# A change to a kernel

A Trainium2 kernel in Tile. Each change is traced through the code before it is run; then its result is given, and at the end why.

## The inputs

From the reference program:

~~~python
D_MODEL = 1024
BATCH = 1
SEQ = 1024
DEPTH = 1
N_META = 16
SSM_WIDTH = D_MODEL // 2
SSM_GROUP = 16
SSM_GROUPS = SSM_WIDTH // SSM_GROUP
SSM_STATE = 64
MLSTM_WIDTH = D_MODEL // 2
MLSTM_HEADS = 4
MLSTM_HEAD_DIM = MLSTM_WIDTH // MLSTM_HEADS
MLSTM_CHUNK = 64
QK_CONV = 4
FFN_DIM = 2816
FFN_CONV = 3
NORM_EPS = 1e-6
PAD_LOG_INPUT_GATE = -1e4
IN_WIDTHS = (SSM_WIDTH, MLSTM_WIDTH, MLSTM_WIDTH, MLSTM_WIDTH, MLSTM_WIDTH, MLSTM_HEADS, MLSTM_HEADS, D_MODEL, D_MODEL)
IN_SPLITS = tuple(int(s) for s in np.cumsum(IN_WIDTHS)[:-1])
N_IN = int(sum(IN_WIDTHS))
HEAD_DIM = 64
D_MIX = D_MODEL
RWKV_WIDTH = D_MIX // 2
ATTN_WIDTH = D_MIX - RWKV_WIDTH
RWKV_HEADS = RWKV_WIDTH // HEAD_DIM
ATTN_HEADS = ATTN_WIDTH // HEAD_DIM
W_LORA = max(32, int(round(1.8 * RWKV_WIDTH ** 0.5 / 32)) * 32)
A_LORA = max(32, int(round(1.8 * RWKV_WIDTH ** 0.5 / 32)) * 32)
G_LORA = max(32, int(round(0.6 * RWKV_WIDTH ** 0.8 / 32)) * 32)
ATTN_COLS = 3 * ATTN_WIDTH
def setup_inputs(seed=0):
    out = dict(first_inputs(seed))
    for name, value in second_inputs(seed + 1).items():
        if name != "x":
            out[name + "_2"] = value
    return out
def setup_inputs(seed=0):
    import zlib
    import numpy as np
    out = dict(_drawn_inputs(seed))
    spreads = {}
    factors = {}
    for name, (base, spread) in spreads.items():
        noise = np.random.default_rng([zlib.crc32(name.encode()), seed]).standard_normal(out[name].shape)
        drawn = base * np.exp(spread * noise) if base else spread * noise
        out[name] = jnp.asarray(drawn.astype(out[name].dtype))
    for name, factor in factors.items():
        out[name] = (out[name] * factor).astype(out[name].dtype)
    return out
~~~

## The kernel

This version passes the check below. Parts that the changes do not touch are left out, as marked.

~~~python
import math
from contextlib import ExitStack, contextmanager
import concourse.bass as bass
import concourse.tile as tile
from concourse import mybir
from concourse._compat import with_exitstack
F32 = mybir.dt.float32
F32R = mybir.dt.float32r
I32 = mybir.dt.int32
AF = mybir.ActivationFunctionType
ALU = mybir.AluOpType
AX = mybir.AxisListType
PSUM = bass.MemoryType.PSUM
DRAM = bass.MemoryType.DRAM
P = 128
D = 1024
KD = 8
NM = 16
T1 = 1040
T2 = 1024
# ... lines 21 to 29 left out
NT = 256
NC = NT // 32
SLOT = 1056
NMM = 3
# ... lines 34 to 43 stand in the diff
        self.const = ctx.enter_context(tc.tile_pool(name="const", bufs=1))
        self.glob = ctx.enter_context(tc.tile_pool(name="glob", bufs=1))
        self.tags = {"XHa": (self.glob, 4), "XHb": (self.glob, 4), "XLa": (self.glob, 4), "XLb": (self.glob, 4), "R": (self.glob, 1), "T": (self.glob, 3)}
        self.wp = ctx.enter_context(tc.tile_pool(name="wp", bufs=2))
        for t in ("wraw", "whi", "wlo"):
            self.tags[t] = (self.wp, 2)
        self.dr = ctx.enter_context(tc.tile_pool(name="dr", bufs=1, space=DRAM))
        self.n, self.sm, self.nsq = 0, None, 2
        self.turn = {"XH": 1, "XL": 1}
    def nm(self, s):
        self.n += 1
        return f"{s}_{self.n}"
    @contextmanager
    def region(self, name, **tags):
        pool = lambda n, b: self.tc.tile_pool(name=n, bufs=b, reuse_waits="tile")
        with pool(name, 1) as p, pool(name + "s", 2) as q, pool(name + "c", 1) as c:
            old = dict(self.tags), self.sm, self.const
            self.sm, self.const = q, c
# ... lines 62 to 67 stand in the diff
    def bank(self, shape, use):
        tag = self.use.get(use, use)
        return self.pp.tile(shape, F32, tag=tag, name=self.nm("p" + use), bufs=NMM if tag == "m" else 1)
    def slot(self, shape, dtype=F32, name="s", tag="S"):
        if tag in self.turn:
            self.turn[tag] ^= 1
            tag += "ab"[self.turn[tag]]
        pool, n = self.tags[tag]
        return pool.tile(shape, dtype, tag=tag, name=self.nm(name), bufs=n)
    def pack(self, sizes, name="pk", tag="S"):
        t = self.slot([P, SLOT], name=name, tag=tag)
        res, o = [], 0
        for n in sizes:
            res.append(t[:, o:o + n])
# ... lines 82 to 84 left out
    def cst(self, shape, dtype=F32, name="c"):
        n = self.nm(name)
        return self.const.tile(shape, dtype, tag=n, name=n)
    def small(self, shape, dtype=F32, tag="t", bufs=None):
        return self.sm.tile(shape, dtype, tag=tag, name=self.nm(tag), bufs=bufs)
    def mm_ps(self, shape):
        return self.bank(shape, "m")
    def q_ps(self, shape):
        if "q" in self.use:
            return self.bank(shape, "q")
        self.nq += 1
        return self.bank(shape, f"x{self.nq % (8 - NMM)}")
    def dram(self, shape, name="d"):
        n = self.nm(name)
        return self.dr.tile(shape, F32, tag=n, name=n)
    def dump(self, name, ap, view=None):
        if name in self.dbg:
            o = self.dbg[name]
            self.nc.sync.dma_start(out=view(o) if view else o, in_=ap)
    def dma(self, out, in_):
        self.nc.sync.dma_start(out=out, in_=in_)
    def tt(self, o, a, b, op, eng=None):
        (eng or self.nc.vector).tensor_tensor(out=o, in0=a, in1=b, op=op)
    def ts(self, o, a, s1, op0, s2=None, op1=None, eng=None):
        kw = {} if op1 is None else {"op1": op1}
        (eng or self.nc.vector).tensor_scalar(out=o, in0=a, scalar1=s1, scalar2=s2, op0=op0, **kw)
    def stt(self, o, a, s, b, op0, op1):
        self.nc.vector.scalar_tensor_tensor(out=o, in0=a, scalar=s, in1=b, op0=op0, op1=op1)
    def act(self, o, a, f, **kw):
        self.nc.scalar.activation(o, a, f, **kw)
    def split(self, src, shape, name="hl", hi_eng="act", tag=("XH", "XL")):
# ... lines 116 to 119 left out
    def split_to(self, hi, lo, src, hi_eng="act"):
        if hi_eng == "act":
            self.nc.scalar.copy(hi, src)
        else:
            self.ts(hi, src, 1.0, ALU.mult, eng=self.nc.gpsimd)
        self.tt(lo, src, hi.bitcast(F32), ALU.subtract)
    def weights(self, segs, gain=None):
        kt = max(k + s.shape[0] // P for s, k, _ in segs)
        m = max(c + s.shape[1] for s, _, c in segs)
        raw = self.wp.tile([P, kt, m], F32, tag="wraw", name=self.nm("wraw"))
# ... lines 130 to 137 left out
    def wcol(self, src, c0, m, gain=None):
# ... lines 139 to 141 left out
        nc.tensor.matmul(ps, a[0], b[0], start=start, stop=False, **kw)
        nc.tensor.matmul(ps, a[0], b[1], start=False, stop=False, **kw)
        nc.tensor.matmul(ps, a[1], b[0], start=False, stop=stop, **kw)
# ... lines 145 to 171 left out
    def more_constants(self):
        nc = self.nc
        self.mpos = self.cst([P, P], name="mpos")
        nc.gpsimd.memset(self.mpos, 0.0)
        nc.gpsimd.affine_select(out=self.mpos, in_=self.mpos, compare_op=ALU.is_ge, fill=-NEG, base=0,
                                pattern=[[1, P]], channel_multiplier=-1)
        self.identr = self.cst([P, P], F32R, name="identr")
        nc.vector.tensor_copy(self.identr, self.ident)
        wq, bq = self.par["w_qk_conv"].rearrange("p (t k) -> p t k", t=4), self.par["b_qk_conv"]
        self.wqk = self.cst([P, 32], name="wqk")
        self.bqk = self.cst([P, 8], name="bqk")
        w = self.wqk.rearrange("p (t k) -> p t k", t=4)
        for k0, s in ((0, 0.5), (4, 0.5 * 128.0 ** -0.5)):
            self.ts(w[:, :, k0:k0 + 4], wq[:, :, k0:k0 + 4], s, ALU.mult)
            self.ts(self.bqk[:, k0:k0 + 4], bq[:, k0:k0 + 4], s, ALU.mult)
    def params(self, specs):
# ... lines 188 to 193 left out
            st = self.wp.tile([P, P], F32, tag="wraw", name=self.nm("pst"))
# ... lines 195 to 209 left out
        for name, src, n in specs:
            if rows + n > P:
                flush()
            group.append((name, src, n))
# ... lines 214 to 221 left out
    def add_sums(self, ps, src, start, stop):
        n, bw = self.blocks(src.shape[1])
        for i in range(n):
            self.nc.tensor.matmul(ps[:bw, i:i + 1], src[:, i * bw:i * bw + bw], self.ones[:, 0:1],
# ... lines 226 to 228 left out
    def rstd(self, ps, w, n, out=None):
        nc = self.nc
        nb, bw = self.blocks(w)
        m, r, t = (self.small([P, 4], tag=f"rst{i}", bufs=2)[:bw, :nb] for i in range(3))
        self.ts(m, ps[:bw, :nb], 1.0 / n, ALU.mult, EPS, ALU.add)
        self.rsqrt_small(r, m, t)
        d = self.slot([P, 4, P], name="rdg", tag="T")[:bw, :nb, :bw]
        self.tt(d, self.ident[:bw, :bw].unsqueeze(1).to_broadcast([bw, nb, bw]), r.unsqueeze(2).to_broadcast([bw, nb, bw]),
                ALU.mult)
        res = self.q_ps([P, w])
        for i in range(nb):
            nc.tensor.matmul(res[:, i * bw:i * bw + bw], self.ones[:bw, :], d[:, i], start=True, stop=True)
        if out is not None:
            nc.scalar.copy(out, res)
        return res
    def square_acc(self, acc, src, j, a, b, scale=1.0):
        if j == 0:
            self.act(acc[:, a:b], src, AF.Square, scale=scale)
        else:
            sq = self.small([P, 512], tag="sq", bufs=self.nsq)[:, :b - a]
# ... lines 249 to 255 stand in the diff
        ps = self.sums_ps()
        self.add_sums(ps, acc[:, a:b], True, True)
        self.rstd(ps, b - a, n, out[:, a:b])
    def load_x(self):
        nc = self.nc
        self.xh = [self.slot([P, T1], F32R, "xh", "XH") for _ in range(KD)]
        self.xl = [self.slot([P, T1], F32R, "xl", "XL") for _ in range(KD)]
        acc = self.slot([P, T1], name="acc")
        nat = []
        for i, (a, b) in enumerate(TOK):
            t = self.slot([P, D], name="xn", tag="Y" if i < 8 else "U")
            src = self.I["meta_tokens"] if i == 0 else self.I["x"][0, a - NM:b - NM, :]
            self.dma(out=t[:b - a, :], in_=src)
            nat.append(t)
        for g in range(3):
            toks = TOK[3 * g:3 * g + 3]
            g0, g1 = toks[0][0], toks[-1][1]
            for k in range(KD):
                ps = self.q_ps([P, g1 - g0])
                for i, (a, b) in enumerate(toks):
# ... lines 276 to 279 left out
                self.tt(l, ps, h.bitcast(F32), ALU.subtract)
                if k == 0:
                    self.act(acc[:, g0:g1], ps, AF.Square)
                else:
                    sq = self.small([P, 512], tag="sq", bufs=self.nsq)[:, :g1 - g0]
                    self.act(sq, ps, AF.Square)
                    self.tt(acc[:, g0:g1], acc[:, g0:g1], sq, ALU.add, eng=nc.gpsimd)
        self.rs = self.slot([P, T1], name="rs", tag="R")
        for a, b in ((0, 416), (416, 832), (832, 1040)):
            self.rstd_chunk(self.rs, acc, a, b, D)
    def spill_x(self):
        self.dx = self.dram([KD, P, T1], "dx")
# ... lines 292 to 295 left out
    def exp_small(self, out, x, shape, tag="S"):
# ... lines 297 to 322 left out
        self.tt(a, ib, rhi.unsqueeze(2).to_broadcast(sh), ALU.mult, eng=g)
        self.tt(b, ib, rlo.unsqueeze(2).to_broadcast(sh), ALU.mult, eng=g)
        self.tt(t, a, b, ALU.add, eng=g)
# ... lines 326 to 329 left out
        self.tt(a, a, b, ALU.add, eng=g)
        self.ts(a, a, 3.1415925, ALU.min, -3.1415925, ALU.max, eng=g)
        self.act(sin, a, AF.Sin, scale=sgn[:, 0:1])
        self.stt(a, a, -1.0, a, ALU.mult, ALU.max)
        self.act(cos, a, AF.Sin, scale=-1.0, bias=self.hpi[:, 0:1])
    def ssm_params(self):
        nc, I, g = self.nc, self.I, self.nc.gpsimd
# ... lines 337 to 345 left out
        ps = self.q_ps([P, 2, G])
# ... lines 347 to 352 left out
        self.dma(out=dt, in_=I["ssm_log_dt"].to_broadcast([P, G]))
# ... lines 354 to 359 left out
        mg, ar, ars = (v9(t) for t in pk[0])
        ais, ain, _ = (v9(t) for t in pk[1])
# ... lines 362 to 401 left out
        b1, b2 = (g16(t) for t in self.pack([512, 512], "b12"))
# ... lines 403 to 408 left out
        self.tt(self.bb, b1, zrb, ALU.mult, eng=g)
        self.tt(bt, b2, zib, ALU.mult, eng=g)
        self.tt(self.bb, self.bb, bt, ALU.add, eng=g)
        self.tt(self.bb2, b2, zrb, ALU.mult, eng=g)
        self.tt(bt, b1, zib, ALU.mult, eng=g)
        self.tt(self.bb2, self.bb2, bt, ALU.subtract, eng=g)
# ... lines 415 to 491 left out
        self.dma(out=du, in_=us)
# ... lines 493 to 511 left out
        self.tt(sw, sw, sin, ALU.mult, eng=g)
        self.tt(z, z, sw, ALU.add, eng=g)
# ... lines 514 to 519 left out
        self.tt(sw, sw, sin, ALU.mult, eng=g)
# ... lines 521 to 531 left out
        self.dma(out=dy, in_=sw)
# ... lines 533 to 549 left out
        self.dma(out=dst[:, F0:], in_=t[:, F0:])
# ... lines 551 to 562 left out
        for _ in range(3):
# ... lines 564 to 570 left out
        ps = self.q_ps([P, 9, 2])
# ... lines 572 to 578 left out
        self.gt = self.small([P, 9, 8], tag="gt", bufs=1)
# ... lines 580 to 610 left out
        self.dma(out=bg, in_=self.I["b_gates"].to_broadcast([P, 8]))
# ... lines 612 to 629 left out
        ps = self.q_ps([P, 2, n])
# ... lines 631 to 664 left out
        self.dma(out=dm.rearrange("n h t -> (n h) t"), in_=mr)
# ... lines 666 to 671 left out
        self.act(floor, floor, AF.Exp, scale=-1.0)
# ... lines 673 to 689 left out
        self.act(th, c, AF.Tanh, scale=0.5 / s)
        self.stt(c, th, 1.0, c, ALU.add, ALU.mult)
        self.dma(out=dst, in_=c)
    def mlstm_head(self, h):
        nc, g = self.nc, self.g
        qT, kT = (self.slot([P, T1], name="qk", tag="U") for _ in range(2))
        self.dma(out=qT, in_=self.dq[0, h])
        self.dma(out=kT, in_=self.dq[1, h])
        mb = self.slot([P, T1], name="mb", tag="T")
        self.dma(out=mb[:, :16], in_=g["dm"][0:1, h, 0:16].to_broadcast([P, 16]))
        self.dma(out=mb[:, 16:].rearrange("p (n t) -> p n t", t=P),
                 in_=g["dm"][1:, h, :].unsqueeze(0).to_broadcast([P, 8, P]))
# ... lines 702 to 709 left out
        self.tt(qs, qs, qT, ALU.mult, eng=nc.gpsimd)
# ... lines 711 to 732 left out
        for i, (a, b) in enumerate(TOK):
# ... lines 734 to 739 left out
            sq = self.small([P, 512], tag="sq", bufs=self.nsq)
# ... lines 741 to 750 left out
        for q, (x0, x1) in enumerate(((0, 5), (5, 9))):
# ... lines 752 to 763 left out
        self.dma(out=to[:, F0:], in_=self.dq[2, h][:, F0:])
# ... lines 765 to 779 left out
    def ssm_glu(self, ya):
        yhl = [self.split(t, [P, T1], "yg") for t in ya]
        res = []
        for j in range(4):
            w = self.wcol(self.I["w_ssm_glu"][0], j * P, P)
            t = self.slot([P, T1], name="gl", tag="T")
            self.proj(w, yhl, CHF, lambda ci, a, b, ps: self.act(t[:, a:b], ps, AF.Tanh, scale=0.5))
            self.stt(t[:, F0:], t[:, F0:], 1.0, ya[j][:, F0:], ALU.add, ALU.mult)
            self.dump("ya2", t[:, F0:], lambda o: o[j][:, F0:])
            h, l = (self.slot([P, T1], F32R, "ya", t) for t in ("XH", "XL"))
            self.split_to(h[:, F0:], l[:, F0:], t[:, F0:])
            res.append((h, l))
        return res
    def merge_a(self, ya):
        res = []
        for j in range(KD):
            w = self.wcol(self.I["w_branch_ssm"][0], j * P, P)
            t = self.slot([P, T1], name="ma", tag="Y")
            self.dma(out=t[:, F0:], in_=self.dg[j][:, F0:])
            self.proj(w, ya, CHF, lambda ci, a, b, ps: self.stt(t[:, a:b], t[:, a:b], 1.0, ps, ALU.add, ALU.mult))
            res.append(t)
        return res
    def merge_b(self, ma, yb):
        res = []
        for j in range(KD):
            w = self.wcol(self.I["w_branch_mlstm"][0], j * P, P)
            t = self.slot([P, T1], name="mb", tag="U")
            self.dma(out=t[:, F0:], in_=self.dg[8 + j][:, F0:])
            h, l = self.slot([P, T1], F32R, "mh", "XH" if j < 4 else "XL"), self.slot([P, T1], F32R, "ml", "S")
            def sink(ci, a, b, ps):
                self.stt(t[:, a:b], t[:, a:b], 1.0, ps, ALU.add, ALU.mult)
                s = ma[j][:, a:b]
                self.tt(s, s, t[:, a:b], ALU.add, eng=self.nc.gpsimd)
                self.split_to(h[:, a:b], l[:, a:b], s)
            self.proj(w, yb, CHF, sink)
# ... lines 815 to 826 stand in the diff
                self.square_acc(acc, ps, j, a, b, 0.25)
# ... lines 828 to 833 stand in the diff
            for j in (KD - 2, KD - 1):
                def sink(ci, a, b, ps):
                    nc.scalar.copy(y[j][:, a:b], ps)
# ... lines 837 to 867 stand in the diff
        for r, i in ((r1, 0), (r2, 1)):
            self.dma(out=r, in_=src[:, c0:c0 + 2 * P].rearrange("(k i p) m -> i p k m", i=2, p=P)[i])
        a11, a21, a12, a22 = r1[:, :, :P], r1[:, :, P:], r2[:, :, :P], r2[:, :, P:]
# ... lines 871 to 873 left out
        for i, (s, a) in enumerate((("a11", a11), ("a12", a12))):
            w[s] = hi[:, 4 * i:4 * i + 4], lo[:, 4 * i:4 * i + 4]
            self.split_to(*w[s], a)
        def piece(a):
            h, l = self.slot([P, 4, P], F32R, "sh", "SH"), self.slot([P, 4, P], F32R, "sl", "SL")
            self.split_to(h, l, a)
            return h, l
        s1, s2 = (self.slot([P, 4, P], name="ss", tag="SS") for _ in range(2))
        self.tt(s1, a21, a22, ALU.add, eng=pool)
        self.tt(s2, s1, a11, ALU.subtract, eng=pool)
        w["s2"] = piece(s2)
        w["s1"] = piece(s1)
        self.tt(a21, a11, a21, ALU.subtract, eng=pool)
        w["s3"] = piece(a21)
# ... lines 888 to 894 stand in the diff
                acc[bank] = [self.bank([P, b - a], ("m", "x0", "m", "x1", "m", "x2", "x3", "x4")[self.bump() % 8]) for a, b in ch]
            for ps, (a, b) in zip(acc[bank], ch):
                for k in range(4):
                    h, l = fx.op[xn][k]
                    self.mm3(ps, (w[wn][0][:, k], w[wn][1][:, k]), (h[:, a:b], l[:, a:b]), start and k == 0, stop and k == 3, skip_group_check=True)
        def out(bank, i, half, add):
            for ps, (a, b) in zip(acc[bank], ch):
                d = dst[i][:, half * n + a:half * n + b]
# ... lines 903 to 906 left out
        prod("a", "a11", "x11", True, False)
        out("a", 0, 0, False)
        prod("b", "a12", "x21", True)
        out("b", 0, 0, True)
        prod("a", "s2", "t2", False, False)
        out("a", 0, 1, False)
        prod("c", "s1", "t1", True, False)
        out("c", 1, 1, False)
        prod("a", "s3", "t3", False, False)
        out("a", 1, 1, True)
        prod("c", "s4", "x22")
        out("c", 0, 1, True)
        prod("a", "a22", "t4")
# ... lines 920 to 923 left out
    def hidden(self, fx, w_gate, w_up, cw, cb, func):
        nc, n = self.nc, fx.n
        self.nb = 0
        res = self.dram([NF, P, T2], "dhid")
        off = 2 * n - T2
# ... lines 929 to 936 stand in the diff
                if z:
                    self.ts(g[:, :z], g[:, z:2 * z], 0.0, ALU.mult)
                self.ts(c[i], g[:, 2:], wc(2), ALU.mult, cb[:, f + i:f + i + 1], ALU.add)
# ... lines 940 to 947 stand in the diff
        return res
    def down(self, hid, w_down, y, last, each=None, after=None, between=None):
        nc = self.nc
        def load(f):
            g = self.slot([P, T2], name="hid", tag="T")
            self.dma(out=g, in_=hid[f])
            gh, gl, wh, wl = (self.slot(s, F32R, "dn", t) for s in ([P, T2], [P, KD, P]) for t in ("XH", "XL"))
            nc.scalar.copy(gh, g)
            self.tt(gl, g, gh.bitcast(F32), ALU.subtract, eng=nc.gpsimd)
            raw = self.wp.tile([P, KD, P], F32, tag="wraw", name=self.nm("wd")) if f % 2 else self.slot([P, KD, P], name="wd", tag="RW")
            self.dma(out=raw, in_=w_down[f * P:f * P + P, :].rearrange("f (k m) -> f k m", m=P))
            self.split_to(wh, wl, raw)
            return (gh, gl), (wh, wl)
        for f in range(0, NF, 2):
            fs = [load(f), load(f + 1)]
            end = f == NF - 2
            for a, b in last if end else CH2:
                for j in range(KD):
                    ps = self.mm_ps([P, b - a])
                    for i, (g, w) in enumerate(fs):
# ... lines 968 to 975 left out
                    after(a, b)
            if between:
# ... lines 978 to 988 stand in the diff
            if a == 0 and j < KD - 1:
                self.square_acc(acc, y[j][:, a:b], j, a, b)
                return
            if a not in tot:
                tot[a] = self.sums_ps()
                if a == 0:
                    self.add_sums(tot[a], acc[:, a:b], True, False)
            self.square_sum(tot[a], y[j][:, a:b], a > 0 and j == 0, j == KD - 1)
        self.down(hid, I["w_ffn_down"][0], y, CH2, each)
        rp = [self.rstd(tot[a], b - a, D) for a, b in CH2]
        self.rs = self.slot([P, T2], name="rs", tag="R")
        self.xh, self.xl = [], []
        for i, (a, b) in enumerate(CH2):
            tot = self.sums_ps()
            for j in range(KD):
                if j % 2 == 0:
                    x1 = self.slot([P, 2, b - a], name="x1", tag="XE")
                    self.dma(out=x1, in_=self.dx1[j:j + 2, :, a:b].rearrange("j p t -> p j t"))
                if i == 0:
                    self.xh.append(self.slot([P, T2], F32R, "xh", "XH"))
                    self.xl.append(self.slot([P, T2], F32R, "xl", "XL"))
                h, l = self.xh[j][:, a:b], self.xl[j][:, a:b]
                t = y[j][:, a:b]
                self.stt(t, t, gp[:, j:j + 1], rp[i], ALU.mult, ALU.mult)
                self.tt(t, t, x1[:, j % 2], ALU.add, eng=nc.gpsimd)
                nc.scalar.copy(h, t)
                self.tt(l, t, h.bitcast(F32), ALU.subtract, eng=nc.gpsimd if j % 2 else None)
                self.square_sum(tot, t, j == 0, j == KD - 1)
                self.dma(out=self.dx2[j, :, a:b], in_=t)
            self.rstd(tot, b - a, D, self.rs[:, a:b])
        for j in range(KD):
            self.dump("x2", y[j], lambda o: o[j])
        self.x = list(zip(self.xh, self.xl))
    def scales(self):
        par = self.par
        hw = self.cst([P, 16], name="hw")
        self.ts(hw[:, :4], par["w0"], 0.5, ALU.mult)
        self.ts(hw[:, 4:8], par["a0"], 0.5, ALU.mult)
# ... lines 1027 to 1032 stand in the diff
        nc, g = self.nc, self.nc.gpsimd
        self.blk = self.cst([P, P], name="blk")
        g.memset(self.blk, 0.0)
        for h in (0, 64):
            g.memset(self.blk[h:h + 64, h:h + 64], 1.0)
        self.mk = self.cst([P, 2, 32], name="mk")
        for r in range(0, P, 32):
            nc.vector.tensor_copy(self.mk[r:r + 32, 1, :], self.triu[:32, :32])
            self.tt(self.mk[r:r + 32, 0, :], self.triu[:32, :32], self.ident[:32, :32], ALU.subtract)
            if r % 64:
                self.ts(self.mk[r:r + 32, 0, :], self.mk[r:r + 32, 0, :], 0.5, ALU.mult)
    def lora_weights(self):
        self.reset = self.small([P, NT], tag="reset", bufs=1)
# ... lines 1046 to 1048 left out
        for i, nme in enumerate(("w_lora_up_2", "a_lora_up_2")):
            raw = self.slot([96, 512], name="lr", tag="V")
# ... lines 1051 to 1053 left out
            self.tt(lw[64:96, i], raw[64:96], lw[64:96, i].bitcast(F32), ALU.subtract)
        self.lw = lw
    def out_gate(self):
        nc = self.nc
        self.dbon = self.dram([4, P, 2, T2], "dbon")
        raw = self.slot([96, 512], name="lr", tag="V")
        self.dma(out=raw, in_=self.I["g_lora_up_2"][0])
        lg = self.slot([96, 2, 512], F32R, "lg", "Y")
        self.split_to(lg[:, 0], lg[:, 1], raw)
        for a, b in CH2:
            raw = self.slot([96, 512], name="gr", tag="V")
            self.dma(out=raw, in_=self.dlora[64:, a:b])
            self.ts(raw, raw, 1.0, ALU.add)
            gd = self.slot([96, 2, 512], F32R, "gd", "Y")
# ... lines 1068 to 1089 left out
        self.dma(out=self.dlora[:P], in_=l1)
        l2 = self.shifted(1664, 32, self.mixl[:, 0:1])
        self.act(l2, l2, AF.Tanh, scale=0.5)
        self.dma(out=self.dlora[P:], in_=l2)
# ... lines 1094 to 1096 left out
        self.dma(out=raw, in_=self.dlora[:64, NT * part:NT * part + NT])
# ... lines 1098 to 1124 left out
    def rwkv_unit(self, g, part, sl):
        nc, v, pool, par = self.nc, self.nc.vector, self.nc.gpsimd, self.par
        u = 2 * part + g
        t0 = NT * part
        ch = lambda t: t.rearrange("p q (c t) -> p q c t", t=32)
        V, tw, cs, sq, rn = (self.slot([P, 2, NT], name="pr", tag="V") for _ in range(5))
# ... lines 1131 to 1136 left out
        src = self.drkv[:, 2 * g:2 * g + 2, :, t0:t0 + NT]
        for q, kk, R, col in pairs:
            self.dma(out=K[:, q], in_=src[1, q].rearrange("p (c t) -> p c t", t=32))
        for q, kk, R, col in pairs:
            self.dma(out=R, in_=src[0, q].rearrange("p (c t) -> p c t", t=32))
        self.dma(out=V, in_=src[2].rearrange("q p t -> p q t"))
        for q, kk, R, col in pairs:
# ... lines 1144 to 1153 left out
        W, WI = ch(tw), ch(cs)
        self.act(tw, cs, AF.Exp, scale=rate)
        self.act(cs, cs, AF.Exp, scale=-rate)
        for e in range(2):
            v.tensor_copy(wd[:, :, :, e], W[64 * e:64 * e + 64, :, :, 31])
        for q, kk, R, col in pairs:
            self.ts(kk, K[:, q], col("k_k"), ALU.mult)
            self.act(ch(sq)[:, q], kk, AF.Square)
        ps = self.q_ps([P, 2, NT])
        nc.tensor.matmul(ps, self.blk, sq, start=True, stop=True)
        self.ts(rn, ps, 1e-24, ALU.max)
        self.act(sq, rn, AF.Ln)
        self.act(sq, sq, AF.Exp, scale=-0.5)
        self.stt(rn, rn, -0.5, sq, ALU.mult, ALU.mult)
        self.tt(rn, rn, sq, ALU.mult, eng=pool)
        self.stt(rn, rn, 1.5, sq, ALU.add, ALU.mult)
        for q, kk, R, col in pairs:
            self.tt(kk, kk, ch(rn)[:, q], ALU.mult)
        x = ch(rn)
        for q, kk, R, col in pairs:
# ... lines 1174 to 1176 left out
        for q, kk, R, col in pairs:
            self.stt(x[:, q], R, col("r_k"), K[:, q], ALU.mult, ALU.mult)
        ps = self.q_ps([P, 2, NT])
        nc.tensor.matmul(ps, self.blk, rn, start=True, stop=True)
        self.tt(sq, ps, V, ALU.mult)
        self.dma(out=self.dbon[2 * g:2 * g + 2, :, 0, t0:t0 + NT].rearrange("q p t -> p q t"), in_=sq)
        LT = [self.slot([P, NC, 2, 32], name="LT", tag="XLb" if u % 3 == 2 else "Y") for _ in range(4)]
        flat = lambda t: t.rearrange("p c i t -> p c (i t)")
        for q, kk, R, col in pairs:
# ... lines 1186 to 1232 left out
    def rwkv_chain(self, g, part, unit):
# ... lines 1234 to 1236 left out
        for c in range(NC):
# ... lines 1238 to 1247 left out
            S = self.rwkv_state(g, cg)
# ... lines 1249 to 1295 left out
    def rwkv_out(self, g, part):
        nc, par, pool = self.nc, self.par, self.nc.gpsimd
# ... lines 1298 to 1301 left out
        self.dma(out=yn, in_=self.dyn[t0:t0 + NT, 2 * g:2 * g + 2, :].rearrange("(t p) q v -> p t q v", p=P))
# ... lines 1303 to 1307 left out
        sq = self.slot([P, n, 64], name="sq", tag="V")
# ... lines 1309 to 1312 left out
        self.tt(y, y, r.unsqueeze(2).to_broadcast([P, n, 64]), ALU.mult, eng=pool)
# ... lines 1314 to 1369 left out
        self.tt(b, b, self.sin.to_broadcast([P, 8, P]), ALU.mult, eng=self.nc.gpsimd)
# ... lines 1371 to 1445 left out
        self.dma(out=self.dmx[h].rearrange("r i t -> i r t"), in_=mh.bitcast(F32))
        self.dma(out=qm[64:66].bitcast(F32), in_=self.dmx[h].rearrange("r i t -> r (i t)"))
    def attn_values(self, j):
        vT = self.slot([P, T2], name="vT", tag="wraw")
        self.dma(out=vT, in_=self.dqkv[2, j])
# ... lines 1451 to 1456 left out
    def attn_sum(self, j, e, hd):
# ... lines 1458 to 1463 left out
        on, st = self.on
        for ch in range(2):
# ... lines 1466 to 1492 left out
        sq = self.slot([P, 8, 2, 64], name="sqa", tag="R")
        self.act(sq, on, AF.Square)
        nc.vector.tensor_reduce(out=ss, in_=sq, axis=AX.X, op=ALU.add)
        f, t = (self.small([P, 8, 2], tag=n, bufs=2) for n in ("af", "at"))
# ... lines 1497 to 1501 left out
        self.tt(on, on, f.unsqueeze(3).to_broadcast([P, 8, 2, 64]), ALU.mult, eng=pool)
        y = self.slot([P, T2], name="yat", tag="R")
        g = self.par["attn_norm_gain"][:, j:j + 1]
        for ch in range(2):
            pb = self.bank([P, 4, P], "a")
            for i in range(4):
                nc.tensor.transpose(pb[:, i], on[:, 4 * ch + i].rearrange("p e v -> p (e v)"), self.ident)
            self.act(y[:, 512 * ch:512 * ch + 512], pb.rearrange("p i t -> p (i t)"), AF.Copy, scale=g)
        self.dump("yattn", y, lambda o: o[j])
        self.dma(out=self.dy[4 + j], in_=y)
    def attn(self):
# ... lines 1513 to 1515 left out
        for i in range(len(heads) + 1):
            cur, nxt = nxt, self.attn_max(*heads[i], hd) if i < len(heads) else None
            if i == 0:
                for _ in nxt:
# ... lines 1520 to 1524 left out
            for _ in cur:
                for _ in range(2 if n % 2 else 1):
                    if mx:
                        next(mx, None)
                n += 1
            if mx:
# ... lines 1531 to 1538 stand in the diff
            self.dma(out=raw, in_=self.dy[j])
            ys.append(self.split(raw, [P, T2], "ys", tag=("V", "XH" if j < 4 else "XL")))
        acc = self.slot([P, T2], name="acc", tag="R")
        self.dx3 = self.dram([KD, P, T2], "dx3")
        x = []
        for j in range(KD):
            x.append(self.slot([P, T2], name="xr", tag="Y"))
            self.dma(out=x[j], in_=self.dx2[j])
        w = lambda j: self.wcol(self.I["w_out_2"][0], j * P, P)
        def sink(j, tot):
            def f(ci, a, b, ps):
                t = x[j][:, a:b]
                self.tt(t, t, ps, ALU.add)
                self.dma(out=self.dx3[j, :, a:b], in_=t)
                if tot is None:
                    self.square_acc(acc, t, j, a, b)
                else:
                    self.square_sum(tot, t, False, j == KD - 1)
# ... lines 1557 to 1580 stand in the diff
                for j in (f - 2, f - 1):
                    x3 = self.slot([P, T2], name="x3", tag="XE")
                    self.dma(out=x3, in_=self.dx3[j])
                    self.tt(y[j], y[j], x3, ALU.add, eng=nc.gpsimd)
        def after(a, b):
            for i in range(a // P, b // P):
                o = self.slot([P, D], name="o", tag="XE")
                ss, m, r, t = (self.small([P, 2], tag=f"fn{i}", bufs=2) for i in range(4))
                pss = []
                for h in range(2):
                    ps = self.q_ps([P, 4, P])
                    for k in range(4):
                        nc.tensor.transpose(ps[:, k, :], y[4 * h + k][:, i * P:i * P + P], self.ident)
                    pss.append(ps.rearrange("p k d -> p (k d)"))
                    self.act(o[:, 512 * h:512 * h + 512], pss[h], AF.Square, accum_out=ss[:, h:h + 1])
                m, r, t = m[:, :1], r[:, :1], t[:, :1]
                self.tt(m, ss[:, :1], ss[:, 1:], ALU.add)
                self.ts(m, m, 1.0 / D, ALU.mult, EPS, ALU.add)
                self.rsqrt_small(r, m, t)
                for h in range(2):
                    c = slice(512 * h, 512 * h + 512)
                    self.stt(o[:, c], pss[h], r[:, 0:1], g[:, c], ALU.mult, ALU.mult)
                self.dma(out=self.out[0, i * P:i * P + P, :], in_=o)
# ... lines 1604 to 1646 stand in the diff
    du = [B.ssm_in(j) for j in range(4)]
    B.spill_x()
    dy = [B.ssm_batch(j, du[j]) for j in range(4)]
    B.merge_gates()
    B.qko()
    B.values()
    B.gate_math()
# ... lines 1654 to 1660 stand in the diff
    B.dy = B.dram([KD, P, T2], "dy2")
    with B.region("b2m", Y=8, K=2, L=3, V=8, U=1):
        B.use = {t: f"x{i}" for i, t in enumerate(("q", "a", "w", "c0", "c1"))}
        B.constants2()
        B.lora_weights()
        B.lora_in()
        B.out_gate()
        B.rkv(0)
        B.rotary_tables()
        B.attn_mask()
        B.attn_tiles()
        B.rwkv()
        B.attn_in()
        B.attn()
# ... lines 1675 to 1688 stand in the diff
        B.psum(ctx)
        B.par = B.params([
            ("g_mix_pre", I["g_mix_pre"][0].rearrange("(k p) -> k p", p=P), 8),
            ("g_mix_post", I["g_mix_post"][0].rearrange("(k p) -> k p", p=P), 8),
            ("w_qk_conv", I["w_qk_conv"][0].rearrange("t (k p) -> (t k) p", p=P), 32),
            ("b_qk_conv", I["b_qk_conv"][0].rearrange("(k p) -> k p", p=P), 8),
            ("g_head_norm", I["g_head_norm"][0].rearrange("(k p) -> k p", p=P), 4),
            ("g_ffn_pre", I["g_ffn_pre"][0].rearrange("(k p) -> k p", p=P), 8),
            ("g_ffn_post", I["g_ffn_post"][0].rearrange("(k p) -> k p", p=P), 8),
            ("b_ffn_conv", I["b_ffn_conv"][0].rearrange("(k p) -> k p", p=P), 22),
            ("w_ffn_conv", I["w_ffn_conv"][0].rearrange("t (k p) -> (t k) p", p=P), 66),
            ("mix_norm_gain", I["mix_norm_gain_2"][0].rearrange("(k p) -> k p", p=P), 8),
            ("mix", I["rwkv_shift_mix_2"][0, :1536].rearrange("(k p) -> k p", p=P), 12),
            ("mix_lora", I["rwkv_shift_mix_2"][0, 1536:1664].rearrange("(k p) -> k p", p=P), 1),
            ("w0", I["w0_2"][0].rearrange("(k p) -> k p", p=P), 4),
            ("a0", I["a0_2"][0].rearrange("(k p) -> k p", p=P), 4),
            ("k_k", I["k_k_2"][0].rearrange("(k p) -> k p", p=P), 4),
            ("k_a", I["k_a_2"][0].rearrange("(k p) -> k p", p=P), 4),
            ("r_k", I["r_k_2"][0].rearrange("(k h) p -> k (h p)", h=2), 4),
            ("ln_x_w", I["ln_x_w_2"][0].rearrange("(k p) -> k p", p=P), 4),
            ("attn_norm_gain", I["attn_norm_gain_2"][0].rearrange("(k p) -> k p", p=P), 4),
            ("ln_x_b", I["ln_x_b_2"][0].rearrange("(k p) -> k p", p=P), 4),
            ("ffn_norm_gain", I["ffn_norm_gain_2"][0].rearrange("(k p) -> k p", p=P), 8),
            ("ffn_conv_b", I["ffn_conv_b_2"][0].rearrange("(k p) -> k p", p=P), 22),
# ... lines 1713 to 1727 stand in the diff
    import concourse.bacc as _bacc
    import concourse.tile as _tile
    from concourse import mybir as _mybir
# ... lines 1731 to 1733 left out
    for name, value in inputs.items():
        a = _np.ascontiguousarray(value)
        arrays[f"in_{name}_dram"] = a
        args[name] = nc.dram_tensor(f"in_{name}_dram", a.shape, _mybir.dt.from_np(a.dtype), kind="ExternalInput").ap()
    shape, dtype = _OUTS[0]
    out = nc.dram_tensor("out_0_dram", shape, _mybir.dt.from_np(_np.dtype(dtype)), kind="ExternalOutput").ap()
    with _tile.TileContext(nc, schedule_with_timeline_sim=True) as tc:
        emit(tc, args, out)
    r = _run(nc, [arrays], core_ids=[0])
    return r.results[0]["out_0_dram"]
~~~

## The check

Each version is built for the chip and then run in the instruction-level simulator with its race detector on. The run must end, and the outputs must be finite and agree with the reference within bounds. A version can fail by a data race, a semaphore race, a deadlock, NaN or inf, wrong values, a read of memory that it has not written, or a refusal by the build. The simulator fills memory that was never written with NaN and refuses most reads of bytes that still belong to an earlier tile. Tile gives a tile its slot at its first write; tiles of one tag take their slots in the order in which the code first writes them, while other ready work may be reordered; a deadlock over slots is found when the kernel is built.

## Change 1, to the kernel above

~~~diff
--- before.py
+++ after.py
@@ -34,10 +34,10 @@
 CH1 = [(0, 352), (352, 696), (696, 1040)]
 F0 = 12
 HF = 514
-CHF = [(12, 354), (354, 696), (696, 1040)]
+CHF = [(12, 268), (268, 526), (526, 782), (782, 1040)]
 CH2 = [(0, 512), (512, 1024)]
 TOK = [(0, 16)] + [(16 + 128 * i, 144 + 128 * i) for i in range(8)]
-FFN_TAGS = dict(XE=3, W=3, RW=2, SH=6, SL=6, SS=2)
+FFN_TAGS = dict(XE=3, WC=1, WU=2, RW=2, SH=6, SL=6, SS=2)
 class Build:
     def __init__(self, ctx, tc, I, out, dbg=None):
         self.tc, self.nc, self.I, self.out, self.dbg = tc, tc.nc, I, out, dbg or {}
@@ -62,6 +62,15 @@
             self.tags.update({t: (p, n) for t, n in tags.items()})
             yield
             self.tags, self.sm, self.const = old
+    @contextmanager
+    def then(self, outer, first, tags, second):
+        with self.region(outer, Y=8), ExitStack() as a, ExitStack() as b:
+            a.enter_context(self.region(first, **tags))
+            def leave():
+                a.close()
+                self.nsq = 1
+                b.enter_context(self.region(second, **FFN_TAGS))
+            yield leave
     def psum(self, ctx):
         self.pp = ctx.enter_context(self.tc.tile_pool(name="ps", bufs=1, space=PSUM))
         self.use, self.nq = {}, 0
@@ -249,7 +258,8 @@
             self.act(sq, src, AF.Square, scale=scale)
             self.tt(acc[:, a:b], acc[:, a:b], sq, ALU.add, eng=self.nc.gpsimd)
     def square_sum(self, ps, src, start, stop, scale=1.0):
-        sq = self.small([P, 512], tag="sq", bufs=self.nsq)[:, :src.shape[1]]
+        n = src.shape[1]
+        sq = self.small([P, 264], tag="sqs", bufs=3)[:, :n] if n <= 264 else self.small([P, 512], tag="sq", bufs=self.nsq)[:, :n]
         self.act(sq, src, AF.Square, scale=scale)
         self.add_sums(ps, sq, start, stop)
     def rstd_chunk(self, out, acc, a, b, n):
@@ -815,12 +825,10 @@
             self.dump("merged4", ma[j][:, F0:], lambda o: o[j][:, F0:])
             res.append((h, l))
         return res
-    def mix_out(self, mg):
+    def mix_out(self, mg, leave):
         nc = self.nc
         y = [self.slot([P, T1], name="y", tag="Y") for _ in range(KD)]
         acc = self.slot([P, T1], name="acc")
-        gq = self.cst([P, KD], name="gq")
-        self.ts(gq, self.par["g_mix_post"], 0.25, ALU.mult)
         for j in range(KD - 2):
             def sink(ci, a, b, ps):
                 nc.scalar.copy(y[j][:, a:b], ps)
@@ -828,6 +836,7 @@
             self.proj(self.wcol(self.I["w_out"][0], j * P, P), mg, CHF, sink)
         w = [self.wcol(self.I["w_out"][0], j * P, P) for j in (KD - 2, KD - 1)]
         self.dx1 = self.dram([KD, P, T2], "dx1")
+        fx = Halves(self, [t[:, F0:] for t in y], HF, self.par["g_ffn_pre"])
         def products(a, b):
             tot = self.sums_ps()
             self.add_sums(tot, acc[:, a:b], True, False)
@@ -837,31 +846,31 @@
                     self.square_sum(tot, ps, False, j == KD - 1, 0.25)
                 self.proj(w[j - KD + 2], mg, [(a, b)], sink)
             return self.rstd(tot, b - a, D)
-        def update(a, b, rp):
+        def update(a, b, rp, tag):
             tot = self.sums_ps()
-            for j0 in range(0, KD, 3):
-                n = min(3, KD - j0)
-                xr = self.slot([P, 3, 352], name="xr", tag="U")[:, :, :b - a]
-                self.dma(out=xr[:, :n], in_=self.dx[j0:j0 + n, :, a:b].rearrange("j p t -> p j t"))
-                for j in range(j0, j0 + n):
+            for j0 in (0, 4):
+                xr = self.slot([P, 4, 258], name="xr", tag=tag)[:, :, :b - a]
+                self.dma(out=xr, in_=self.dx[j0:j0 + 4, :, a:b].rearrange("j p t -> p j t"))
+                for j in range(j0, j0 + 4):
                     t = y[j][:, a:b]
-                    self.stt(t, t, gq[:, j:j + 1], rp, ALU.mult, ALU.mult)
-                    self.tt(t, t, xr[:, j - j0], ALU.add, eng=nc.gpsimd)
+                    self.stt(t, t, self.gq[:, j:j + 1], rp, ALU.mult, ALU.mult)
+                    self.tt(t, t, xr[:, j - j0], ALU.add, eng=None if j % 3 == 2 else nc.gpsimd)
                     self.square_sum(tot, t, j == 0, j == KD - 1)
                     a1 = max(a, NM)
                     self.dma(out=self.dx1[j, :, a1 - NM:b - NM], in_=y[j][:, a1:b])
-            return tot
-        fx = Halves(self, [t[:, F0:] for t in y], HF, self.par["g_ffn_pre"])
-        rp = [products(a, b) for a, b in CHF[:2]]
-        for i, (a, b) in enumerate(CHF):
-            tot = update(a, b, rp[i])
-            if i == 0:
-                rp.append(products(*CHF[2]))
             fx.scale(a - F0, b - F0, self.rstd(tot, b - a, D))
-            if i == 1:
-                fx.first()
+        rp = [products(*CHF[i]) for i in (0, 1)]
+        for i in (0, 1):
+            update(*CHF[i], rp[i], "U")
+            fx.early(CHF[i][0] - F0, CHF[i][1] - F0)
+            rp.append(products(*CHF[i + 2]))
+        leave()
+        for i in (2, 3):
+            update(*CHF[i], rp[i], "XE")
+            fx.front(CHF[i][0] - F0 - HF, CHF[i][1] - F0 - HF)
+        fx.back()
         return fx
-    def unit(self, fx, src, c0, dst):
+    def unit(self, fx, src, c0, dst, fine=False):
         nc, n, pool = self.nc, fx.n, self.nc.gpsimd
         r1 = self.wp.tile([P, 4, 2 * P], F32, tag="wraw", name=self.nm("wra"))
         r2 = self.slot([P, 4, 2 * P], name="wrb", tag="RW")
@@ -888,7 +897,7 @@
         self.tt(a12, a12, s2, ALU.subtract, eng=pool)
         w["s4"] = piece(a12)
         w["a22"] = piece(a22)
-        ch = [(0, n)] if n <= 512 else [(0, 256), (256, n)]
+        ch = [(0, 256), (256, n)] if fine or n > 512 else [(0, n)]
         acc = {}
         def prod(bank, wn, xn, start=False, stop=True):
             if start:
@@ -929,8 +938,8 @@
         z = max(0, 2 - off)
         for f in range(0, NF, 2):
             gt = [self.slot([P, z + 2 * n], name="gt", tag="T") for _ in range(2)]
-            self.unit(fx, w_gate, f * P, [g[:, z:] for g in gt])
-            c = [self.slot([P, T2], name="cv", tag="TW"[i]) for i in range(2)]
+            self.unit(fx, w_gate, f * P, [g[:, z:] for g in gt], f == 0)
+            c = [self.slot([P, T2], name="cv", tag=("T", "WC")[i]) for i in range(2)]
             for i in range(2):
                 wc = lambda t: cw[:, NF * t + f + i:NF * t + f + i + 1]
                 g = gt[i][:, z + off - 2:]
@@ -940,8 +949,8 @@
                 self.stt(c[i], g[:, 1:1 + T2], wc(1), c[i], ALU.mult, ALU.add)
                 self.stt(c[i], g[:, :T2], wc(0), c[i], ALU.mult, ALU.add)
                 self.act(c[i], c[i], func)
-            u = [self.slot([P, 2 * n], name="up", tag="W") for _ in range(2)]
-            self.unit(fx, w_up, f * P, u)
+            u = [self.slot([P, 2 * n], name="up", tag="WU") for _ in range(2)]
+            self.unit(fx, w_up, f * P, u, f == 0)
             for i in range(2):
                 self.tt(u[i][:, off:], u[i][:, off:], c[i], ALU.mult, eng=nc.gpsimd)
                 self.dma(out=res[f + i], in_=u[i][:, off:])
@@ -978,11 +987,10 @@
                 between(f)
     def ffn1(self, fx):
         nc, I, par = self.nc, self.I, self.par
-        fx.second()
         hid = self.hidden(fx, I["w_ffn_gate"][0], I["w_ffn_up"][0], par["w_ffn_conv"], par["b_ffn_conv"], AF.Gelu_apprx_tanh)
         gp = par["g_ffn_post"]
         y = [self.slot([P, T2], name="y", tag="Y") for _ in range(KD)]
-        acc = self.slot([P, T2], name="acc", tag="W")
+        acc = self.slot([P, T2], name="acc", tag="WC")
         self.dx2 = self.dram([KD, P, T2], "dx2")
         tot = {}
         def each(j, a, b):
@@ -1027,6 +1035,8 @@
         self.ts(hw[:, 8:12], par["k_a"], 0.5, ALU.mult)
         self.ts(hw[:, 12:], par["k_a"], -0.5, ALU.mult, 1.0, ALU.add)
         self.w0h, self.a0h, self.ka1, self.ka0 = (hw[:, i:i + 4] for i in (0, 4, 8, 12))
+        self.gq = self.cst([P, KD], name="gq")
+        self.ts(self.gq, par["g_mix_post"], 0.25, ALU.mult)
         self.mixl = self.cst([32, 1], name="mixl")
         self.dma(out=self.mixl, in_=self.I["rwkv_shift_mix_2"][:, 1664:1696].rearrange("o p -> p o"))
     def constants2(self):
@@ -1531,8 +1541,8 @@
                 for _ in mx:
                     pass
                 nxt = self.attn_sum(*heads[i], hd)
-    def mix_out2(self):
-        nc = self.nc
+    def mix_out2(self, leave):
+        nc, n = self.nc, T2 // 2
         ys = []
         for j in range(KD):
             raw = self.slot([P, T2], name="yr", tag="YR")
@@ -1557,24 +1567,32 @@
             return f
         for j in range(KD - 2):
             self.proj(w(j), ys, CH2, sink(j, None))
-        fx = Halves(self, x, T2 // 2, self.par["ffn_norm_gain"])
+        fx = Halves(self, x, n, self.par["ffn_norm_gain"])
         wl = [w(j) for j in (KD - 2, KD - 1)]
-        for a, b in CH2:
+        def products(a, b):
             tot = self.sums_ps()
             self.add_sums(tot, acc[:, a:b], True, False)
             for j in (KD - 2, KD - 1):
                 self.proj(wl[j - KD + 2], ys, [(a, b)], sink(j, tot))
-            fx.scale(a, b, self.rstd(tot, b - a, D))
-            if a == 0:
-                fx.first()
+            return self.rstd(tot, b - a, D)
+        ch = [(a, a + 256) for a in range(0, T2, 256)]
+        rs = [products(*ch[i]) for i in (0, 1)]
+        for i in (0, 1):
+            fx.scale(*ch[i], rs[i])
+            fx.early(*ch[i])
+            rs.append(products(*ch[i + 2]))
+        leave()
+        for i in (2, 3):
+            fx.scale(*ch[i], rs[i])
+            fx.front(ch[i][0] - n, ch[i][1] - n)
+        fx.back()
         return fx
     def ffn2(self, fx):
         nc, I, par = self.nc, self.I, self.par
-        fx.second()
         w = I["w_ffn_up_2"][0]
         hid = self.hidden(fx, w[:, :FF], w[:, FF:], par["ffn_conv_w"], par["ffn_conv_b"], AF.Silu)
         y = [self.slot([P, T2], name="y", tag="Y") for _ in range(KD)]
-        g = self.slot([P, D], name="g", tag="W")
+        g = self.slot([P, D], name="g", tag="WC")
         self.dma(out=g, in_=I["final_norm_gain_2"].unsqueeze(0).to_broadcast([P, D]))
         def between(f):
             if f in (2, 4, 6, 8):
@@ -1604,43 +1622,45 @@
         self.down(hid, I["w_ffn_down_2"][0], y, [(a, a + 256) for a in range(0, T2, 256)], None, after, between)
 class Halves:
     def __init__(self, B, x, n, gain):
-        self.B, self.x, self.n, self.gain, self.op = B, x, n, gain, {}
+        self.B, self.x, self.n, self.gain, self.op, self.tmp = B, x, n, gain, {}, None
     def scale(self, a, b, rs):
         for k in range(KD):
             t = self.x[k][:, a:b]
             self.B.stt(t, t, self.gain[:, k:k + 1], rs, ALU.mult, ALU.mult)
-    def add(self, name, tag, src):
-        t = self.B.slot([P, 2, self.n], F32R, name, tag)
-        self.B.split_to(t[:, 0], t[:, 1], src)
-        self.op.setdefault(name, []).append((t[:, 0], t[:, 1]))
-    def first(self):
+    def put(self, name, k, tag, src, a, b):
+        op = self.op.setdefault(name, [])
+        if k == len(op):
+            t = self.B.slot([P, 2, self.n], F32R, name, tag)
+            op.append((t[:, 0], t[:, 1]))
+        self.B.split_to(op[k][0][:, a:b], op[k][1][:, a:b], src)
+    def early(self, a, b):
         for i, (name, tag) in enumerate((("x11", "XH"), ("x21", "XL"))):
             for k in range(4):
-                self.add(name, tag, self.x[2 * k + i][:, :self.n])
-    def second(self):
-        B, n, pool, x = self.B, self.n, self.B.nc.gpsimd, self.x
-        tmp = []
-        def front(k):
-            x11, x12, x21, x22 = (x[2 * k + i][:, h * n:h * n + n] for i in range(2) for h in range(2))
-            tmp.append(B.slot([P, 2, n], name="t12", tag="T"))
-            t1, t2 = tmp[k][:, 0], tmp[k][:, 1]
+                self.put(name, k, tag, self.x[2 * k + i][:, a:b], a, b)
+    def front(self, a, b):
+        B, n, pool = self.B, self.n, self.B.nc.gpsimd
+        if self.tmp is None:
+            self.tmp = B.slot([P, 2, 2, 258], name="t12", tag="WC")
+            u, v = (B.slot([P, 2, n], name="t34", tag="WU") for _ in range(2))
+            x = self.x
+            self.t3 = [x[0], x[2], x[4], v[:, 0]]
+            self.t4 = [x[1], x[3], u[:, 0], v[:, 1]]
+        for k in range(4):
+            x11, x12, x21, x22 = (self.x[2 * k + i][:, h * n + a:h * n + b] for i in range(2) for h in range(2))
+            t1, t2 = (self.tmp[:, k % 2, i, :b - a] for i in range(2))
             B.tt(t1, x12, x11, ALU.subtract)
             B.tt(t2, x22, t1, ALU.subtract)
-            self.add("t2", "XH", t2)
-            self.add("t1", "XL", t1)
-            B.tt(t1, x22, x12, ALU.subtract, eng=pool)
-            B.tt(t2, x21, t2, ALU.subtract, eng=pool)
-        def back(k):
-            self.add("x22", ("XE", "R", "Y", "Y")[k], x[2 * k + 1][:, n:2 * n])
-            self.add("t3", "Y" if k else "XE", tmp[k][:, 0])
-            self.add("t4", "Y" if k else "XE", tmp[k][:, 1])
+            self.put("t2", k, "XH", t2, a, b)
+            self.put("t1", k, "XL", t1, a, b)
+            B.tt(self.t3[k][:, a:b], x22, x12, ALU.subtract, eng=pool)
+            B.tt(self.t4[k][:, a:b], x21, t2, ALU.subtract, eng=pool)
+    def back(self):
+        n = self.n
         for k in range(4):
-            if k == 3:
-                back(0)
-            front(k)
-        for k in range(1, 4):
-            back(k)
-def block1(B, upto=99):
+            self.put("x22", k, ("XE", "R", "Y", "Y")[k], self.x[2 * k + 1][:, n:2 * n], 0, n)
+            self.put("t3", k, "Y" if k else "XE", self.t3[k][:, :n], 0, n)
+            self.put("t4", k, "Y" if k else "XE", self.t4[k][:, :n], 0, n)
+def block1(B, leave):
     B.load_x()
     B.x = list(zip(B.xh, B.xl))
     B.ssm_params()
@@ -1654,7 +1674,7 @@
     ya = B.ssm_glu([B.ssm_out(j, dy[j]) for j in range(4)])
     yb = [B.mlstm_head(h) for h in range(4)]
     mg = B.merge_b(B.merge_a(ya), yb)
-    return B.mix_out(mg)
+    return B.mix_out(mg, leave)
 def block2(B):
     B.rstate = {}
     B.nsq = 2
@@ -1675,14 +1695,10 @@
         for part in range(T2 // NT):
             for g in range(2):
                 B.rwkv_out(g, part)
-    B.nsq = 1
     B.use = {}
-    with B.region("y2", Y=8):
-        with B.region("m2", V=8, YR=6):
-            fx = B.mix_out2()
-        with B.region("f2", **FFN_TAGS):
-            B.ffn2(fx)
-def emit(tc, I, out, dbg=None, upto=99):
+    with B.then("y2", "m2", dict(V=8, YR=6), "f2") as leave:
+        B.ffn2(B.mix_out2(leave))
+def emit(tc, I, out, dbg=None):
     with ExitStack() as ctx:
         B = Build(ctx, tc, I, out, dbg)
         B.constants()
@@ -1713,15 +1729,10 @@
             ("ffn_conv_w", I["ffn_conv_w_2"][0].rearrange("t (k p) -> (t k) p", p=P), 66),
         ])
         B.scales()
-        with B.region("y1", Y=8):
-            with B.region("b1", S=10, U=2):
-                B.more_constants()
-                fx = block1(B, upto)
-            B.nsq = 1
-            with B.region("f1", **FFN_TAGS):
-                B.ffn1(fx)
-        if upto > 2:
-            block2(B)
+        with B.then("y1", "b1", dict(S=10, U=2), "f1") as leave:
+            B.more_constants()
+            B.ffn1(block1(B, leave))
+        block2(B)
 _OUTS = [((1, 1024, 1024), "float32")]
 def kernel(**inputs):
     import numpy as _np
~~~

### Trace

1. The hunks, in order.
- `CHF` goes from three chunks to four: (12,268), (268,526), (526,782), (782,1040). Tag `W` (3) becomes `WC` (1) and `WU` (2).
- `then` adds a region swap; `leave` closes the first region, sets `nsq = 1` and opens the FFN region.
- `square_sum` gets tag `sqs`, [P,264], 3 buffers, for widths up to 264.
- `mix_out` has `gq` moved out, `xr` as [P,4,258] in `U` or `XE`, and new order products/update/early/leave/front/back.
- `unit` gains `fine`; `hidden` passes `f == 0` and uses `WC`/`WU`.
- `ffn1`/`ffn2` lose `second()`; `acc` and `g` move to `WC`.
- `scales` writes `self.gq`.
- `mix_out2` works in 256-wide chunks.
- `Halves` gets `put`, `early`, `front`, `back`, keeping t3/t4 partly in place.
- - `block2` and `emit` use `then`; `block1` takes `leave`.

2. Do the chunks tile the halves? With F0 = 12 and HF = 514, `early` gets (0,256) and (256,514). `front` gets 526-526 = 0 to 256, then 256 to 1040-526 = 514. The widest piece is 258, equal to the last dim of `t12` and `xr`. In `mix_out2`, n = 512 and the pieces are (0,256), (256,512) twice. Every column of each operand is written. `tmp[..., 256:258]` and `u[:, 1]` stay unwritten and are never read.

3. Does in-place t3/t4 destroy a live input? `x11, x12, x21, x22` unpack as x[2k] first half, x[2k] second, x[2k+1] first, x[2k+1] second. For k = 0, `t1 = x12 - x11` and `t2 = x22 - t1` come first; then t3[0] overwrites x[0][:, a:b], which is x11, already copied by `early` and not read again. t4[0] = x21 - t2 overwrites x[1][:, a:b], its own input at the same index. k = 1 uses x[2] and x[3], k = 2 uses x[4] and `u`, and k = 3 uses `v` only. Second halves stay intact for `x22` in `back`. The formulas match the old t1..t4.

4. Can `back` starve for Y slots? All eight Y slots hold x[0..7]. The new Y tiles in write order are t3[1], t4[1], x22[2], t3[2], t4[2], x22[3], t3[3], t4[3]; k = 0 goes to three `XE`, and x22[1] to `R`.
- Before t3[1], x[0] and x[1] are finished (k = 0 in `back`), and x[6] after `front`.
- k = 1 then frees x[2] and x[3]. Five tiles are needed up to t4[2], and those five slots are free.
- x22[2] frees x[5], t3[2] frees x[4], and x22[3] frees x[7] before t4[3].
- Under strict rotation, t3[1] takes x[0]'s slot and so on up to t4[3] taking x[7]'s; each holder's last read stands earlier in the code. No cycle.

5. XH/XL. `early` now runs before products(2) and (3), while `mg` still holds XH (j<4) and XL (j>=4), four each. `self.turn` alternates, so four successive tiles take two of `a` and two of `b`; mg plus x11 is 4+4 of the 8 XH slots, and likewise XL with x21. t2 and t1 follow the last product, so mg is released. In `mix_out2`, the low parts of `ys` count the same.

6. WC, WU, XE. `t12` is WC's first tile; its last read is in `front`, before c[1]. `u` then `v` are created in the order of first write (k = 2, k = 3) and read last in `back`, ahead of `up`. XE gets four `xr` tiles one after another, then three for `back`. `acc`/`g` claim WC after `hidden`. `gt`, `gt` and c[0] fit T's three.

7. PSUM. `rstd` results rotate over five x banks. `sums_ps` is left out. Were it `q_ps`, the old order would put update(1)'s `tot` at call 9 on rp[1]'s bank (call 4) while rp[1] was still being read, and the passing version would lock; so it is not in that rotation. If so, rp0 to rp3 fall on calls 1, 2, 4, 6 and the scales on 3, 5, 7, 8. Call 6 reuses call 1's bank after update(0); call 7 reuses call 2's after update(1). Clean.

8. `fine` banks: with two chunks a unit takes six successive entries of the eight-entry list. The x entries differ and at most three are "m", matching NMM = 3. This is what n = 514 used throughout f1.

9. `proj` is left out. If it held one "m" bank per chunk at once, four chunks would exceed three banks. `down` and the sinks (`ci, a, b, ps`) suggest one bank per chunk, but no printed line settles it.

10. `then`: `a.close()` restores tags, `sm` and `const` of the outer region before the second region saves them. `acc`, `mg` and `xr` in `U` are last used before `leave`; `x` lives in the outer Y pool. `self.gq` sits in the outer const pool, since `scales` runs before any region and after `params`. No printed `tag="W"` remains.

11. Engines and widths: the added GpSimd operations touch SBUF only, as the Trainium skill's PSUM page requires; `stt` has one PSUM input. 258 splits into 3x86 and 256 into 2x128, within `rst`'s four columns.

12. Space. `sqs` adds 3x1056 = 3168 bytes per region, and m2 keeps `nsq = 2` (another 2048). For f1:
- - XH/XL 16x4160 = 66560, R 4160, T 12672, wp 25344, Y 33792: 142528.
- - XE 12384, WC 4128, WU 8256, RW 8192, SH/SL 24576, SS 4096: 61632.
- `sq` 2048, `sqs` 3168, parameters about 1252, constants and smalls about 1900.

This comes to about 212500 against the roughly 208 KiB (212992) the Trainium skill's SBUF page gives as usable. Constants and some tag sizes are in left-out lines, so the exact total stays open; the estimate fits.

13. Weighing. The riskiest access is t3/t4 written over x, closed by `early` and by each k touching only its own rows first; the Y order in `back` closes the slot question. What is left is SBUF space and the unseen `proj`. Neither is shown to fail. Forecast: the version passes, with a refusal for space or a slot deadlock as the remaining risks.

Verdict before the run: it passes the check (chance of passing: 79 in 100).

### Result

The version passed the check.

## Why change 1 passed

A near version deadlocked:

~~~text
DeadlockException: Deadlock detected!
Tile wra_1288_9937 (needed by I-9939, InstDMACopy from kernel.py::114) is waiting for a slot of tag 'wraw' of pool 'wp' (bufs=2); all of that tag's slots are held by wra_1238_9471, wra_1262_9701.
Tile wrb_1289_9938 (needed by I-9940, InstDMACopy from kernel.py::114) is waiting for a slot of tag 'RW' of pool 'f1' (bufs=2); all of that tag's slots are held by wrb_1239_9472, wrb_1263_9702.
Tile sh_1246_9489 (needed by I-9491, InstTensorCopy from kernel.py::131) is waiting for a slot of tag 'SH' of pool 'f1' (bufs=6); all of that tag's slots are held by sh_1218_9249, sh_1220_9253, sh_1222_9258, sh_1224_9263, sh_1226_9267, sh_1244_9485.
[cut]
~~~

From that version to this one:

~~~diff
--- before.py
+++ after.py
@@ -867,5 +867,5 @@
         leave()
         for i in (2, 3):
-            update(*CHF[i], rp[i], "WU")
+            update(*CHF[i], rp[i], "XE")
             fx.front(CHF[i][0] - F0 - HF, CHF[i][1] - F0 - HF)
         fx.back()
~~~

The place that could most easily break is the `"XE"` in `update(*CHF[i], rp[i], "XE")`.

`front` creates `u` and `v` in `WU`, which has two slots. They are first written at k = 2 and k = 3 of the first `front` and read last in `back()`, after the second `front`. With `"WU"`, the second trip's `xr` needs a slot that only `back()` can release, while `back()` needs that trip's `update` and `front` first: a cycle. With `"XE"` (three slots), each `xr` is released by its own adds, and `back()` takes XE slots only afterwards.

The rule that decides is the code's write order together with the stated rule that Tile gives a slot at the first write.

The printed message shows downstream victims; it is cut and never names `WU`, but the one changed line and the printed code pin the pair. The SH numbering fits: sh_1218 to sh_1226 are likely the five pieces of the first `unit`, with sh_1244 from the next. Its `prod("a", "s2", "t2", False, False)` needs columns 256 to 514 of `t2`, which only the second `front` writes, so later `wraw` and `RW` loads wait too. Such a deadlock is found while building, so nothing reaches a chip.

The trace in hindsight. The forecast was right. Step 6 decided it: it places `u` and `v` in WU, "read last in `back`", and the four `xr` in XE. It did not ask what happens if the second `update` shares WU with them, and step 13 ranked other accesses as riskiest.

Step 2 is false in "`tmp[..., 256:258]` and `u[:, 1]` stay unwritten": in `mix_out` the second `front` covers 256 to 514, so it writes and reads all 258 columns of `tmp`; only the 256-wide `mix_out2` leaves the last two alone. The part on `u[:, 1]` is true.

The slot counts of step 4 recount correctly. Step 7's "the passing version would lock" does not follow, though: the later `stt` reads of `rp[1]` do not wait on `tot`, so they may run first and free the bank, and the place of `sums_ps` stays open. Steps 7, 9, 11 (the 3x86 split) and 12 lean on left-out lines. The pass settles the doubts over space and `proj`'s banks for the build.

To carry over. When a two-trip loop holds long-lived tiles of a tag from its first trip until after the loop, check that no later trip first-writes another tile of that tag beyond its slots.
